# Adding the last expert's rows back on chip, and the final row norm split between ScalarE and VectorE

A Trainium2 kernel in raw Bass, reviewed for correctness before it was run.

## The reference

~~~python
import math
import jax, jax.numpy as jnp
from jax import lax
import numpy as np
D_MODEL = 1024
BATCH = 1
SEQ = 256
DEPTH = 2
DEC_BATCH = 8
DEC_SEQ = 8
PAST_LEN = 2048
PAGE_SIZE = 128
CHUNK = 128
D_A = D_MODEL // 2
CH_A = 128
G_A = D_A // CH_A
D_B = D_MODEL // 2
EXPAND_B = 128
H_B = D_B // EXPAND_B
DK_B = EXPAND_B
DV_B = D_B // H_B
HGRN_CHUNK = 64
SPLITS = [D_A, D_A, D_B, D_B, D_B, D_B, D_MODEL, D_MODEL]
IN_COLS = sum(SPLITS)
D_FF = ((8 * D_MODEL // 3 + 127) // 128) * 128
N_EXPERTS = 8
TOP_K = 2
N_DENSE = (DEPTH + 1) // 2
N_MOE = DEPTH // 2
EPS = 1e-6
kernel_name = "gmlp_hgrn2_gated_hybrid_step"
def rms_norm(x, g):
    xf = x.astype(jnp.float32)
    y = xf * lax.rsqrt(jnp.mean(xf * xf, axis=-1, keepdims=True) + EPS)
    return (y * g.astype(jnp.float32)).astype(x.dtype)
def layer_norm(x, g, b):
    xf = x.astype(jnp.float32)
    mu = jnp.mean(xf, axis=-1, keepdims=True)
    xc = xf - mu
    y = xc * lax.rsqrt(jnp.mean(xc * xc, axis=-1, keepdims=True) + EPS)
    return (y * g.astype(jnp.float32) + b.astype(jnp.float32)).astype(x.dtype)
def chunk_spatial_gate(u, v, w_s, b_s):
    bsz, L, _ = v.shape
    n = -(-L // CHUNK)
    pad = n * CHUNK - L
    vp = jnp.pad(v, ((0, 0), (0, pad), (0, 0))).reshape(bsz, n, CHUNK, G_A, CH_A)
    w = w_s * jnp.tril(jnp.ones((CHUNK, CHUNK), w_s.dtype))
    mixed = jnp.einsum('gts,bnsgc->bntgc', w, vp) + b_s.T[None, None, :, :, None]
    mixed = mixed.reshape(bsz, n * CHUNK, D_A)[:, :L]
    return u * mixed
def hgrn2_recurrence(q, logf, k, v, s0):
    bsz, L, H, _ = q.shape
    DV = v.shape[-1]
    C = math.gcd(L, HGRN_CHUNK)
    n = L // C
    def to_chunks(t):
        return t.reshape(bsz, n, C, H, t.shape[-1]).swapaxes(0, 1)
    causal = jnp.tril(jnp.ones((C, C), bool))[None, :, :, None, None]
    def step(S, inp):
        qc, gc, kc, vc = inp
        G = jnp.cumsum(gc, axis=1)
        o_inter = jnp.einsum('bthd,bhdv->bthv', qc * jnp.exp(G), S)
        decay = jnp.exp(jnp.where(causal, G[:, :, None] - G[:, None, :], -jnp.inf))
        scores = jnp.einsum('bthd,bshd,btshd->bhts', qc, kc, decay)
        o_intra = jnp.einsum('bhts,bshv->bthv', scores, vc)
        G_last = G[:, -1]
        k_dec = kc * jnp.exp(G_last[:, None] - G)
        S = jnp.exp(G_last)[..., None] * S + jnp.einsum('bshd,bshv->bhdv', k_dec, vc)
        return S, o_inter + o_intra
    S, o = lax.scan(step, s0, (to_chunks(q), to_chunks(logf), to_chunks(k), to_chunks(v)))
    return o.swapaxes(0, 1).reshape(bsz, L, H, DV), S
def token_mixer(xn, s0, lb, w_in, ln_v_g, ln_v_b, w_spatial, b_spatial, hgrn_norm_g,
                w_branch_a, w_branch_b, w_out):
    bsz, L, _ = xn.shape
    z = xn @ w_in
    cuts = list(np.cumsum(SPLITS)[:-1])
    u, v, q, fz, iz, gz, gate_a, gate_b = jnp.split(z, cuts, axis=-1)
    u = jax.nn.gelu(u, approximate=False)
    v = layer_norm(jax.nn.gelu(v, approximate=False), ln_v_g, ln_v_b)
    a = chunk_spatial_gate(u, v, w_spatial, b_spatial)
    logf = jnp.logaddexp(jnp.log(lb), jnp.log1p(-lb) + jax.nn.log_sigmoid(fz.astype(jnp.float32)))
    kf = -jnp.expm1(logf)
    qf = jax.nn.silu(q.astype(jnp.float32))
    shp = (bsz, L, H_B, DK_B)
    o, s_new = hgrn2_recurrence(qf.reshape(shp), logf.reshape(shp), kf.reshape(shp),
                                iz.astype(jnp.float32).reshape(bsz, L, H_B, DV_B), s0)
    o = o * lax.rsqrt(jnp.mean(o * o, axis=-1, keepdims=True) + EPS)
    o = o * hgrn_norm_g.astype(jnp.float32).reshape(H_B, DV_B)
    b = o.reshape(bsz, L, D_B).astype(xn.dtype) * jax.nn.silu(gz)
    merged = jax.nn.sigmoid(gate_a) * (a @ w_branch_a) + jax.nn.sigmoid(gate_b) * (b @ w_branch_b)
    return merged @ w_out, s_new, v
def swiglu(h, w_gate, w_up, w_down):
    return (jax.nn.silu(h @ w_gate) * (h @ w_up)) @ w_down
def moe_swiglu(h, router_w, w_gate, w_up, w_down):
    logits = (h @ router_w).astype(jnp.float32)
    top_v, top_i = lax.top_k(logits, TOP_K)
    gates = jax.nn.softmax(top_v, axis=-1)
    combine = jnp.sum(jax.nn.one_hot(top_i, N_EXPERTS, dtype=jnp.float32) * gates[..., None], axis=-2)
    combine = combine.astype(h.dtype)
    out = jnp.zeros_like(h)
    for e in range(N_EXPERTS):
        out = out + combine[..., e:e + 1] * swiglu(h, w_gate[e], w_up[e], w_down[e])
    return out
def trunk(x, s_in, collect_rows, params):
    (norm_mix_g, w_in, ln_v_g, ln_v_b, w_spatial, b_spatial, lower_bounds, hgrn_norm_g,
     w_branch_a, w_branch_b, w_out, norm_ffn_g, dense_w_gate, dense_w_up, dense_w_down,
     router_w, moe_w_gate, moe_w_up, moe_w_down, final_norm_g) = params
    lb_cum = jnp.cumsum(jax.nn.softmax(lower_bounds.astype(jnp.float32), axis=0), axis=0)
    lb_all = lb_cum - lb_cum[0:1]
    h = x
    states, rows = [], []
    for l in range(DEPTH):
        mix, s_new, v = token_mixer(rms_norm(h, norm_mix_g[l]), s_in[l], lb_all[l], w_in[l],
                                    ln_v_g[l], ln_v_b[l], w_spatial[l], b_spatial[l],
                                    hgrn_norm_g[l], w_branch_a[l], w_branch_b[l], w_out[l])
        h = h + mix
        hn = rms_norm(h, norm_ffn_g[l])
        if l % 2 == 0:
            i = l // 2
            h = h + swiglu(hn, dense_w_gate[i], dense_w_up[i], dense_w_down[i])
        else:
            i = l // 2
            h = h + moe_swiglu(hn, router_w[i], moe_w_gate[i], moe_w_up[i], moe_w_down[i])
        states.append(s_new)
        if collect_rows:
            rows.append(v)
    y = rms_norm(h, final_norm_g)
    new_rows = jnp.stack(rows) if collect_rows else None
    return y, jnp.stack(states), new_rows
def setup_inputs(seed: int = 0) -> dict:
    key = jax.random.key(seed)
    ks = jax.random.split(key, 24)
    f32 = jnp.float32
    def nrm(k, shape, scale):
        return jax.random.normal(k, shape, f32) * scale
    def gain(k, shape):
        return 1.0 + 0.05 * jax.random.normal(k, shape, f32)
    return {
        "x_prompt": nrm(ks[0], (BATCH, SEQ, D_MODEL), 1.0),
        "x_sample": nrm(ks[1], (DEC_BATCH, DEC_SEQ, D_MODEL), 1.0),
        "state_hgrn": nrm(ks[2], (DEPTH, DEC_BATCH, H_B, DK_B, DV_B), 0.5),
        "norm_mix_g": gain(ks[3], (DEPTH, D_MODEL)),
        "w_in": nrm(ks[4], (DEPTH, D_MODEL, IN_COLS), D_MODEL ** -0.5),
        "ln_v_g": gain(ks[5], (DEPTH, D_A)),
        "ln_v_b": nrm(ks[6], (DEPTH, D_A), 0.02),
        "w_spatial": nrm(ks[7], (DEPTH, G_A, CHUNK, CHUNK), CHUNK ** -0.5),
        "b_spatial": gain(ks[8], (DEPTH, G_A, CHUNK)),
        "lower_bounds": nrm(ks[9], (DEPTH, D_B), 0.5),
        "hgrn_norm_g": gain(ks[10], (DEPTH, D_B)),
        "w_branch_a": nrm(ks[11], (DEPTH, D_A, D_MODEL), D_A ** -0.5),
        "w_branch_b": nrm(ks[12], (DEPTH, D_B, D_MODEL), D_B ** -0.5),
        "w_out": nrm(ks[13], (DEPTH, D_MODEL, D_MODEL), D_MODEL ** -0.5),
        "norm_ffn_g": gain(ks[14], (DEPTH, D_MODEL)),
        "dense_w_gate": nrm(ks[15], (N_DENSE, D_MODEL, D_FF), D_MODEL ** -0.5),
        "dense_w_up": nrm(ks[16], (N_DENSE, D_MODEL, D_FF), D_MODEL ** -0.5),
        "dense_w_down": nrm(ks[17], (N_DENSE, D_FF, D_MODEL), D_FF ** -0.5),
        "router_w": nrm(ks[18], (N_MOE, D_MODEL, N_EXPERTS), D_MODEL ** -0.5),
        "moe_w_gate": nrm(ks[19], (N_MOE, N_EXPERTS, D_MODEL, D_FF), D_MODEL ** -0.5),
        "moe_w_up": nrm(ks[20], (N_MOE, N_EXPERTS, D_MODEL, D_FF), D_MODEL ** -0.5),
        "moe_w_down": nrm(ks[21], (N_MOE, N_EXPERTS, D_FF, D_MODEL), D_FF ** -0.5),
        "final_norm_g": gain(ks[22], (D_MODEL,)),
    }
def reference(x_prompt, x_sample, state_hgrn, norm_mix_g, w_in, ln_v_g, ln_v_b, w_spatial,
              b_spatial, lower_bounds, hgrn_norm_g, w_branch_a, w_branch_b, w_out, norm_ffn_g,
              dense_w_gate, dense_w_up, dense_w_down, router_w, moe_w_gate, moe_w_up,
              moe_w_down, final_norm_g):
    params = (norm_mix_g, w_in, ln_v_g, ln_v_b, w_spatial, b_spatial, lower_bounds, hgrn_norm_g,
              w_branch_a, w_branch_b, w_out, norm_ffn_g, dense_w_gate, dense_w_up, dense_w_down,
              router_w, moe_w_gate, moe_w_up, moe_w_down, final_norm_g)
    s_zero = jnp.zeros((DEPTH, x_prompt.shape[0], H_B, DK_B, DV_B), jnp.float32)
    y_prompt, s_prompt, _ = trunk(x_prompt, s_zero, False, params)
    y_sample, s_sample, v_rows = trunk(x_sample, state_hgrn.astype(jnp.float32), True, params)
    new_state_hgrn_prompt = s_prompt.astype(x_prompt.dtype)
    new_state_hgrn_sample = s_sample.astype(state_hgrn.dtype)
    new_state_chunk_v_sample = v_rows
    return (y_prompt, y_sample, new_state_hgrn_prompt, new_state_hgrn_sample, new_state_chunk_v_sample)
_drawn_inputs = setup_inputs
def setup_inputs(seed=0):
    import zlib
    import numpy as np
    out = dict(_drawn_inputs(seed))
    spreads = {}
    factors = {}
    for name, (base, spread) in spreads.items():
        noise = np.random.default_rng([zlib.crc32(name.encode()), seed]).standard_normal(out[name].shape)
        drawn = base * np.exp(spread * noise) if base else spread * noise
        out[name] = __import__('jax').numpy.asarray(drawn.astype(out[name].dtype))
    for name, factor in factors.items():
        out[name] = (out[name] * factor).astype(out[name].dtype)
    return out
~~~

## The kernel before

This version passed the check below.

Parts that the change does not touch are left out, as marked.

~~~python
import concourse.bass as bass
from concourse import mybir
from contextlib import ExitStack
def hybrid_trunk_program(nc, A, OUT):
    F = mybir.dt.float32
    R = mybir.dt.float32r
    I32 = mybir.dt.int32
    U32 = mybir.dt.uint32
    ALU = mybir.AluOpType
    ACT = mybir.ActivationFunctionType
    D = A["x_prompt"].shape[2]
    TP = A["x_prompt"].shape[1]
    NSEQ, LS = A["x_sample"].shape[0], A["x_sample"].shape[1]
    T = TP + NSEQ * LS
    LAYERS = A["w_in"].shape[0]
    KD = D // 128
    DA = A["ln_v_g"].shape[1]
    H = DA // 128
    FF = A["dense_w_gate"].shape[2]
    KF = FF // 128
    NE = A["router_w"].shape[2]
    TOK = [(0, 128), (128, 128), (256, 64)]
    NT = len(TOK)
    STAT = [(t0, 0) if sz == 128 else (t0 + sz - 128, 128 - sz) for t0, sz in TOK]
    CH = 64
    NPC = TP // CH
    PAIRS = TP // 128
    EPS = 1e-6
    LEVELS = [32, 16, 8, 4, 2, 1]
    COL = {"u": 0, "v": DA, "q": 2 * DA, "forget": 3 * DA, "value": 4 * DA, "out_gate": 5 * DA,
           "gate_a": 6 * DA, "gate_b": 6 * DA + D}
    CHUNK = 2048
    AHEAD = 3
    PIECE = CHUNK // 2
    RING = 2 * AHEAD
    BANKS = 4
# ... lines 37 to 63 left out
    MIX = [("forget", 0), ("forget", 1), ("q", 0), ("q", 1), ("value", 0), ("value", 1), ("v", 0), ("v", 1),
# ... lines 65 to 67 left out
    KCUT = [(0, 8), (8, 8), (16, KF - 16)]
    FFN = [(s, i) for i in range(KF // 2) for s in ("gate", "up")] + \
# ... lines 70 to 95 left out
    NDENSE = len(chunks)
    assert NDENSE % AHEAD == 0
    groups = [(512 * j, min(512, FF - 512 * j)) for j in range(-(-FF // 512))]
    ECH = []
# ... lines 100 to 106 left out
    NEC = len(ECH)
    assert NEC % AHEAD == 0
    NG = len(groups)
    closing = {(s, j): max(i for i, x in enumerate(ECH) if x[0] == s and x[1] == j)
               for s in ("gate", "up") for j in range(NG)}
    CAP = 128
# ... lines 113 to 142 left out
    NROW = 2 * LAYERS * KD + 2 * LAYERS * H
# ... lines 144 to 165 left out
    BLOCKS = -(-T // CAP)
    NMORE = (BLOCKS - 1) * NE
# ... lines 168 to 180 left out
    V = later("value", [128, NT, DA], F, o); o += 4 * NT * DA
# ... lines 182 to 187 left out
    Z = later("level_product", [128, H, T], F, o); o += W5
    e_at = o
    E = later("level_decay", [128, H, T], F, o); o += W5
    Q = later("query", [128, H, T], F, o); o += W5
    k_at = o
    K = later("key", [128, H, T], F, o); o += W5
    g_at = o
    G = later("log_decay", [128, H, T], F, o); o += W5
    kdt = later("key_decayed_tok", [128, NT, DA], F, o)
    o += 4 * NT * DA
    QE = later("query_decayed", [128, H, T], F, o); o += W5
# ... lines 199 to 211 left out
    hf = later("hidden", [128, 2, T], F, o + 8 * T)
    assert o + 16 * T <= nc.sbuf_usable_end
    o = region
    acc = later("sum_rows", [128, NT, D], F, o); o += 4 * NT * D
    hn = later("normed_rows", [128, NT, D], F, o); o += 4 * NT * D
    He = later("expert_hidden", [128, FF], F, o); o += 4 * FF
    heh = later("expert_hidden_high", [128, KF, CAP], R, o); o += 4 * KF * CAP
    hel = later("expert_hidden_low", [128, KF, CAP], R, o); o += 4 * KF * CAP
    assert o <= nc.sbuf_usable_end
    xeh = later("expert_in_high", [128, KD, CAP], R, xh_at)
    xel = later("expert_in_low", [128, KD, CAP], R, xl_at)
    sge = later("expert_silu", [128, 2, 512], F, xh_at + 4 * KD * CAP)
    assert 8 * KD * CAP + 4 * NT * CAP <= 4 * KD * T and 4 * T + 8 * D <= 4 * KD * T
    pick = later("pick", [128, NT, CAP], F, xh_at + 8 * KD * CAP)
    xrow = later("expert_rows", [128, D], F, m_at)
    Y = later("expert_out", [128, D], F, m_at + 4 * D)
    lo_ = xl_at + 4 * KD * CAP
    lg = later("logits", [128, NT, 8], F, lo_)
    top = later("top_values", [128, NT, 8], F, lo_ + 96)
# ... lines 231 to 245 left out
    HN = nc.dram_tensor("normed_rows_kept", (T + CAP, D), F, kind="Internal").ap()
    SUM = nc.dram_tensor("sum_rows_kept", (T + CAP, D), F, kind="Internal").ap()
    ctx = ExitStack()
    bank = [ctx.enter_context(nc.psum_tensor(f"bank{i}", [128, 512], F)) for i in range(8)]
    def sem(name):
        return ctx.enter_context(nc.semaphore(name))
# ... lines 252 to 354 left out
    heh_ready = sem("expert_hidden_high_ready")
    hel_ready = sem("expert_hidden_low_ready")
    idx_psum = sem("row_of_slot_psum")
    idx_ready = sem("row_of_slot_ready")
    kept = sem("row_of_slot_out_ready")
    hn_out = sem("normed_rows_out")
    xrow_in = sem("expert_rows_in")
    y_ready = sem("expert_out_ready")
    y_added = sem("expert_out_added")
    acc_in = [sem(f"sum_rows_in_{t}") for t in range(NT)]
    sum_psum = sem("residual_rows_psum")
    sum_done = sem("residual_rows_done")
    fsq_ready = sem("final_square_sum_ready")
    froot_ready = sem("final_root_ready")
    fout_ready = sem("final_rows_ready")
    y_out = sem("y_out")
    columns_ready = sem("slot_column_ready")
    shift_done = sem("slots_shifted")
    MB = mark_after[-1]
    OUTS = [(t, hf_) for t in range(NT) for hf_ in range(2)]
    DOWN_BANK = 6
    KEEP_AT, CHOOSE_AT, INDEX_AT = 1, 1, 2
    LAST_TURN, ROWS_TURN = 1, 3
    NKEEP = 3
    ROW_BANK = [0, 1, 2, 3, 5, 6]
    NO = len(OUTS)
    def width(i):
        return ECH[i % NEC][4] * ECH[i % NEC][6]
    def group_tiles(j):
        c0, cols = groups[j]
        return range(c0 // 128, (c0 + cols) // 128)
    def any_extra(eng):
        eng.wait_ge(table_ready, 1)
        return eng.value_load(full[0:1, NMORE:NMORE + 1], min_val=0, max_val=1) > 0
    def extra_block(eng, n):
        more = eng.value_load(full[0:1, bass.ds(n, 1)], min_val=0, max_val=1)
        item = eng.value_load(items[0:1, bass.ds(n, 1)], min_val=0, max_val=NMORE) + NE
        return more > 0, item
    def extra_blocks(eng, run):
        with eng.If(any_extra(eng)):
            with eng.Fori(0, NMORE) as n:
# ... lines 396 to 404 left out
    NLEV = len(LEVELS)
    GATES_AT, KEYS_AT, SUMS_AT, DECAYS_AT, DIAGONAL_AT, TURN_AT, SCORES_AT, LN_AT, MIX_AT = 2, 3, 4, 5, 6, 7, 7, 8, 10
    STATES_AT, OUT_AT, SAMPLE_AT, ONORM_AT, B_AT = 14, 15, 16, 20, 21
    SCORES = PAIRS + 1
    NSCORE = sum(SCORES if lv <= LS // 2 else PAIRS for lv in [0] + LEVELS)
# ... lines 410 to 416 left out
    P_MIX, P_FFN, P_LB, P_HG = 0, LAYERS * KD, 2 * LAYERS * KD, 2 * LAYERS * KD + LAYERS * H
    block = ctx.enter_context(nc.Block())
    @block.sync
    def _(sp):
        sp.dma_start(xt[:, 0:PAIRS, :], A["x_prompt"][0].rearrange("(t p) d -> p t d", p=128)).then_inc(x_in[0], 16)
        sp.dma_start(xt[0:64, PAIRS, :], A["x_sample"].rearrange("b j d -> (b j) d")).then_inc(x_in[1], 16)
        for n, (name, k) in enumerate((("norm_mix_g", KD), ("norm_ffn_g", KD), ("lower_bounds", H), ("hgrn_norm_g", H))):
            r = (P_MIX, P_FFN, P_LB, P_HG)[n]
            sp.dma_start(prow[r:r + LAYERS * k, :], A[name].rearrange("l (k p) -> (l k) p", p=128)).then_inc(rows_in, 16)
        for c, (src, kt, cols) in enumerate(chunks):
            for half in range(2):
                p = 2 * c + half
                ks = slice(half * (kt // 2), (half + 1) * (kt // 2))
                if p >= RING:
                    sp.wait_ge(low_done, p - RING + 1)
                sp.dma_start(raw[:, p % RING, 0:kt // 2 * cols].rearrange("p (k n) -> p k n", n=cols),
                             src[:, ks]).then_inc(raw_full[p % RING], 16)
        def load_expert(item, e):
            for i, (kind, j, part, k0, kt, c0, cols) in enumerate(ECH):
                for half in range(2):
                    p = 2 * i + half
                    sp.wait_ge(low_done, 2 * NEC * item + (2 * NDENSE + p - RING + 1))
                    sp.dma_start(raw[:, p % RING, 0:kt // 2 * cols].rearrange("p (k n) -> p k n", n=cols),
                                 rows(A["moe_w_" + kind][0, e], k0 + half * (kt // 2), kt // 2, c0, cols)).then_inc(
                                     raw_full[p % RING], 16)
        with sp.Fori(0, NE) as e:
            load_expert(e, e)
        extra_blocks(sp, lambda item, n: load_expert(item, n % NE))
        for t in range(NT):
            sp.wait_ge(fout_ready, t + 1)
            if t < PAIRS:
                sp.dma_start(OUT["y_prompt"][0, 128 * t:128 * t + 128, :], acc[:, t, :]).then_inc(y_out, 16)
            else:
                sp.dma_start(OUT["y_sample"].rearrange("b j d -> (b j) d"), acc[0:64, t, :]).then_inc(y_out, 16)
        sp.wait_ge(y_out, 16 * NT)
    @block.gpsimd
    def _(pool):
        links = [0]
        def link(ins):
# ... lines 456 to 496 left out
        nc.gpsimd.tensor_copy(r8[:].rearrange("p (b t) -> p b t", t=LS),
                              ident[0:LS, 0:LS].unsqueeze(1).broadcast_to([LS, NSEQ, LS])).then_inc(consts_ready, 1)
        def load_s0(L, hd):
            pool.dma_start(s0[hd][:], A["state_hgrn"][L, :, hd].rearrange("b p v -> p b v")).then_inc(s0_in[hd], 16)
        def spread_values(L, hd):
            values = V[0:64, PAIRS, 128 * hd:128 * hd + 128]
            nc.gpsimd.tensor_tensor(vex[:], values.unsqueeze(1).broadcast_to([64, NSEQ, 128]),
                                    bmask[:].unsqueeze(2).broadcast_to([64, NSEQ, 128]), ALU.mult).then_inc(vex_ready, 1)
        layer_params(0)
        pool.dma_start(rw[:], A["router_w"][0].rearrange("(k p) e -> p k e", p=128)).then_inc(router_in, 16)
        pool.wait_ge(consts_ready, 1)
        for L in range(LAYERS):
            pool.wait_ge(layer_in, 64 * (L + 1))
            for j, (_, sz) in enumerate(TOK):
                pool.wait_ge(vn_scaled, NT * L + j + 1)
                link(nc.gpsimd.tensor_tensor(vn[0:sz, j, :], vn[0:sz, j, :], lng[0:sz], ALU.mult))
                nc.gpsimd.tensor_tensor(vn[0:sz, j, :], vn[0:sz, j, :], lnb[0:sz], ALU.add).then_inc(vn_ready, 1)
            pool.wait_ge(vn_ready, NT * (L + 1))
            pool.dma_start(OUT["v_rows"][L].rearrange("b j c -> (b j) c"), vn[0:64, PAIRS, :]).then_inc(vrow_out, 16)
# ... lines 516 to 543 left out
        pool.dma_start(gfin[:], A["final_norm_g"].partition_broadcast(128)).then_inc(gfin_in, 16)
        pool.wait_ge(sum_done, NO)
        pool.dma_start(SUM[0:TP].rearrange("(t p) d -> p t d", p=128), acc[:, 0:PAIRS, :]).then_inc(y_added, 16)
        pool.dma_start(SUM[TP:T], acc[0:64, PAIRS, :]).then_inc(y_added, 16)
        pool.dma_start(SUM[T:T + CAP], acc[:, 0, :]).then_inc(y_added, 16)
        def gather():
            pool.indirect_dma_start(out=xrow[:], out_offset=None, in_=HN,
                                    in_offset=bass.IndirectOffsetOnAxis(ap=idx[:, 0:1], axis=0)).then_inc(xrow_in, 16)
        def scatter_add():
            pool.indirect_dma_start(out=SUM, out_offset=bass.IndirectOffsetOnAxis(ap=idx_s[:, 0:1], axis=0), in_=Y[:],
                                    in_offset=None, compute_op=ALU.add).then_inc(y_added, 16)
        def extra(item, n):
            chosen = pool.snap(pool.to_reg(item + 1))
            written = pool.snap(pool.to_reg(2 * item + (NO + 2)))
            pool.wait_ge(hn_out, 48)
            pool.wait_ge(idx_ready, chosen)
            gather()
            pool.wait_ge(hn_out, 48)
            pool.wait_ge(y_ready, written)
            scatter_add()
            pool.wait_ge(y_added, 16 * item + (16 * NKEEP + 16))
        pool.wait_ge(hn_out, 48)
        pool.wait_ge(idx_ready, 1)
        gather()
        for item in range(NE):
            if item + 1 < NE:
                pool.wait_ge(idx_ready, item + 2)
                gather()
            pool.wait_ge(y_added, 16 * (NKEEP + item))
            pool.wait_ge(y_ready, NO + 2 * item + 2)
            scatter_add()
        pool.wait_ge(y_added, 16 * (NKEEP + NE))
        extra_blocks(pool, extra)
        for t, (t0, sz) in enumerate(TOK):
            pool.dma_start(acc[0:sz, t, :], SUM[t0:t0 + sz]).then_inc(acc_in[t], 16)
    @block.scalar
    def _(act):
        links = [0]
        fn = nc.scalar.activation
        def link(ins):
            links[0] += 1
            ins.then_inc(act_link, 1)
            act.wait_ge(act_link, links[0])
        def split_high(c, half):
            n = piece_width(c)
            p = 2 * c + half
            act.wait_ge(raw_full[p % RING], 16 * (p // RING + 1))
            if p >= RING:
                act.wait_ge(pe_mark, mark_after[p - RING])
            fn(whi[:, p % RING, 0:n], raw[:, p % RING, 0:n], ACT.Copy).then_inc(high_done, 1)
        def square(n, j):
            if n == 0:
# ... lines 596 to 599 left out
            if 8 * n + j >= 2:
                act.wait_ge(summed, KD * n + j - 1)
            fn(sq[:, j % 2, :], h[:, j, :], ACT.Square).then_inc(squared, 1)
        def norm(n, parts=True):
            act.wait_ge(stat_psum, n + 1)
            if n:
                act.wait_ge(xn_ready, KD * n)
            fn(rcol[:], bank[4][:, 0:NT], ACT.Sqrt, bias=eps_t[:], scale=1.0 / D).then_inc(root_ready, 1)
            if parts:
                for j in range(KD):
                    act.wait_ge(xn_ready, KD * n + j + 1)
                    fn(xh[:, j, :], xn[:, j, :], ACT.Copy).then_inc(xh_ready, 1)
        def empties(L, sec, j, out, f, psz=128, cols=T, scale=1.0):
            b, mark = tile[(L, sec, j)][0:2]
            act.wait_ge(pe_mark, mark)
            fn(out, bank[b][0:psz, 0:cols], f, scale=scale).then_inc(act_emptied, 1)
        nc.scalar.preload_act_table(ACT.Sqrt)
        act.wait_ge(first_ready, 3)
# ... lines 618 to 629 left out
        for L in range(LAYERS):
# ... lines 631 to 738 left out
            if L % 2 == 0:
# ... lines 740 to 744 left out
                for i, (sec, part) in enumerate(FFN):
# ... lines 746 to 758 left out
                    if sec == "up":
                        for j in (0, 1):
                            act.wait_ge(dve_emptied, tile[(L, "up", 2 * part + j)][3])
                            fn(fh[:, 2 * part + j, :], hf[:, j, :], ACT.Copy).then_inc(hid_high, 1)
        norm(2 * LAYERS - 1, parts=False)
        act.wait_ge(pstate_out, 16 * LAYERS)
# ... lines 765 to 767 left out
        for n, (t, hf_) in enumerate(OUTS):
            act.wait_ge(sum_psum, n + 1)
            fn(acc[0:TOK[t][1], t, 512 * hf_:512 * hf_ + 512], bank[ROW_BANK[n]][0:TOK[t][1], :], ACT.Copy).then_inc(
                sum_done, 1)
        act.wait_ge(lgt_psum, 1)
        fn(lgt[:], bank[7][0:NE, 0:T], ACT.Copy).then_inc(lgt_ready, 1)
        for n, (t, hf_) in enumerate(OUTS):
            act.wait_ge(hn_psum, n + 1)
            fn(hn[0:TOK[t][1], t, 512 * hf_:512 * hf_ + 512], bank[ROW_BANK[n]][0:TOK[t][1], :], ACT.Copy).then_inc(
                y_ready, 1)
        act.wait_ge(y_ready, NO)
        act.dma_start(HN[0:TP].rearrange("(t p) d -> p t d", p=128), hn[:, 0:PAIRS, :]).then_inc(hn_out, 16)
        act.dma_start(HN[TP:T], hn[0:64, PAIRS, :]).then_inc(hn_out, 16)
        act.dma_start(HN[T:T + CAP], hn[:, 0, :]).then_inc(hn_out, 16)
        act.wait_ge(top_ready, 1)
        fn(g1[:, 0], g1[:, 0], ACT.Exp).then_inc(gap_top, 1)
        def expert_in_high(item):
            for hh in range(2):
                act.wait_ge(xg_psum, 2 * item + hh + 1)
                fn(xeh[:, 4 * hh:4 * hh + 4, :], bank[hh][:], ACT.Copy).then_inc(xg_high, 1)
        def hidden_high(item, j):
            ts = group_tiles(j)
            act.wait_ge(het_psum, NG * item + j + 1)
            fn(heh[:, ts[0]:ts[-1] + 1, :], bank[4 + j % 2][:, 0:128 * len(ts)], ACT.Copy).then_inc(heh_ready, 1)
        def high_of(item, i, half):
            n = piece_width(NDENSE + i % NEC)
            p = 2 * i + half
            act.wait_ge(raw_full[p % RING], 16 * (2 * NEC // RING) * item + 16 * (2 * NDENSE // RING + p // RING + 1))
            act.wait_ge(pe_mark, 2 * NEC * item + (MB + p - RING + 1))
            fn(whi[:, p % RING, 0:n], raw[:, p % RING, 0:n], ACT.Copy).then_inc(high_done, 1)
        def chunk(item, i, last, ahead):
            if i + AHEAD < last:
# ... lines 800 to 802 left out
            if kind == "gate" and closed:
                act.wait_ge(pe_mark, 2 * NEC * item + (MB + 2 * i + 2))
                if j >= 2:
                    act.wait_ge(he_ready, NG * item + (j - 1))
                fn(sge[:, j % 2, 0:cols], bank[2 * (j % 2)][:, 0:cols], ACT.Silu).then_inc(gate_emptied, 1)
            if i + AHEAD < last:
                high_of(item, i + AHEAD, 1)
            if kind == "up" and closed:
                if j:
                    hidden_high(item, j - 1)
            if kind == "down" and j == LAST_TURN:
                hidden_high(item, NG - 1)
            if kind == "down" and j == ROWS_TURN and ahead:
                expert_in_high(item + 1)
            if i == NEC - 1:
                act.wait_ge(pe_mark, 2 * NEC * item + (MB + 2 * NEC))
                act.wait_ge(kept, item + 1)
                for hh in range(2):
                    fn(Y[:, 512 * hh:512 * hh + 512], bank[DOWN_BANK + hh][:], ACT.Copy, scale=gate_s[:, 0:1]).then_inc(
                        y_ready, 1)
        def extra(item, n):
            for i in range(AHEAD):
                for half in range(2):
                    high_of(item, i, half)
            expert_in_high(item)
            for i in range(NEC):
                chunk(item, i, NEC, False)
        expert_in_high(0)
        with act.Fori(0, NE - 1) as e:
            for i in range(NEC):
                chunk(e, i, 2 * NEC, True)
        for i in range(NEC):
            chunk(NE - 1, i, NEC, False)
        extra_blocks(act, extra)
        for t, (_, sz) in enumerate(TOK):
            act.wait_ge(fsq_ready, t + 1)
            fn(rf[0:sz, t:t + 1], ssf[0:sz, t:t + 1], ACT.Sqrt, bias=eps_t[0:sz], scale=1.0 / D).then_inc(froot_ready, 1)
    @block.vector
    def _(dve):
        links = [0]
        v = nc.vector
        def link(ins):
            links[0] += 1
            ins.then_inc(dve_link, 1)
            dve.wait_ge(dve_link, links[0])
        def split_low(c, half):
# ... lines 849 to 851 left out
            v.tensor_tensor(wlo[:, p % RING, 0:n], raw[:, p % RING, 0:n],
                            whi[:, p % RING, 0:n].bitcast(F), ALU.subtract).then_inc(low_done, 1)
        def add_square(n, j):
            dve.wait_ge(squared, KD * n + j + 1)
# ... lines 856 to 859 left out
            else:
                dve.wait_ge(summed, KD * n + j)
                v.tensor_tensor(ssum[:], ssum[:], sq[:, j % 2, :], ALU.add).then_inc(summed, 1)
        def norm(n, parts=True):
            col = (P_FFN if n % 2 else P_MIX) + KD * (n // 2)
            dve.wait_ge(root_ready, n + 1)
            v.reciprocal(rcol[:], rcol[:]).then_inc(rinv_ready, 1)
            dve.wait_ge(spread_psum, n + 1)
            for j in range(KD + 1):
                if j < KD:
                    v.scalar_tensor_tensor(out=xn[:, j, :], in0=h[:, j, :], scalar=prm[:, col + j:col + j + 1],
                                           in1=bank[4][:, 0:T], op0=ALU.mult, op1=ALU.mult).then_inc(xn_ready, 1)
                if j and parts:
                    dve.wait_ge(xh_ready, KD * n + j)
                    v.tensor_tensor(xl[:, j - 1, :], xn[:, j - 1, :], xh[:, j - 1, :].bitcast(F),
                                    ALU.subtract).then_inc(xl_ready, 1)
        def waits_tile(L, sec, j):
            b, mark, _, _, _ = tile[(L, sec, j)]
            dve.wait_ge(pe_mark, mark)
            return bank[b]
        def add_residual(L, sec, j):
            b = waits_tile(L, sec, j)
            v.tensor_tensor(h[:, j, :], h[:, j, :], b[:, 0:T], ALU.add).then_inc(dve_emptied, 1)
        dve.wait_ge(prm_psum, 1)
        v.tensor_copy(prm[:], bank[7][:, 0:NROW]).then_inc(prm_ready, 1)
# ... lines 885 to 903 left out
        for L in range(LAYERS):
# ... lines 905 to 1099 left out
            if L % 2 == 0:
                norm(2 * L + 1)
                for i, (sec, part) in enumerate(FFN):
# ... lines 1103 to 1117 left out
                    if sec == "up":
                        for j in (0, 1):
                            dve.wait_ge(hid_high, 2 * part + j + 1)
                            v.tensor_tensor(fl[:, 2 * part + j, :], hf[:, j, :], fh[:, 2 * part + j, :].bitcast(F),
                                            ALU.subtract).then_inc(hid_low, 1)
        norm(2 * LAYERS - 1, parts=False)
        link(v.memset(lg[:], 0.0))
# ... lines 1125 to 1134 left out
        link(v.tensor_copy(topf[:], topi[:]))
        v.tensor_tensor(g1[:, 0], top[:, :, 1], top[:, :, 0], ALU.subtract).then_inc(top_ready, 1)
        row = iota[:, 0:NE].unsqueeze(1).broadcast_to([128, NT, NE])
        link(v.tensor_tensor(m1[:], row, topf[:, :, 0:1].broadcast_to([128, NT, NE]), ALU.is_equal))
        link(v.tensor_tensor(m2[:], row, topf[:, :, 1:2].broadcast_to([128, NT, NE]), ALU.is_equal))
        v.tensor_tensor(mk[:], m1[:], m2[:], ALU.add).then_inc(chosen_ready, 1)
        link(v.memset(slot[:], -1.0))
        dve.wait_ge(gap_top, 1)
# ... lines 1143 to 1154 left out
        link(v.tensor_scalar(slot[:, 0:PAIRS], slot[:, 0:PAIRS], -1.0, None, ALU.add))
        v.tensor_scalar(slot[0:64, PAIRS], slot[0:64, PAIRS], -1.0, None, ALU.add).then_inc(shift_done, 1)
        def choose(item, e, shifts=1):
            dve.wait_ge(shift_done, shifts)
# ... lines 1159 to 1164 left out
            for t, (_, sz) in enumerate(TOK):
                ins = v.tensor_scalar(pick[0:sz, t], iota[0:sz], cslot[0:sz, t:t + 1], None, ALU.is_equal)
            ins.then_inc(pick_ready, 1)
        def rows_of_slots(item):
            dve.wait_ge(idx_psum, item + 1)
            if not isinstance(item, int) or item:
                dve.wait_ge(kept, item)
            v.tensor_copy(gate[:], bank[DOWN_BANK][:, 1:2])
            v.tensor_tensor(idx[:], bank[DOWN_BANK][:, 0:1], own_row[:], ALU.add).then_inc(idx_ready, 1)
        def keep_rows(item):
            dve.wait_ge(idx_ready, item + 1)
            dve.wait_ge(y_added, 16 * item + 16 * NKEEP)
            v.tensor_copy(gate_s[:], gate[:])
            v.tensor_copy(idx_s[:], idx[:]).then_inc(kept, 1)
        def expert_in_low(item):
            for hh in range(2):
                dve.wait_ge(xg_high, 2 * item + hh + 1)
                v.tensor_tensor(xel[:, 4 * hh:4 * hh + 4, :].rearrange("p k s -> p (k s)"), bank[hh][:],
                                xeh[:, 4 * hh:4 * hh + 4, :].rearrange("p k s -> p (k s)").bitcast(F),
                                ALU.subtract).then_inc(xg_low, 1)
        def hidden_low(item, j):
            ts = group_tiles(j)
            dve.wait_ge(heh_ready, NG * item + j + 1)
            v.tensor_tensor(hel[:, ts[0]:ts[-1] + 1, :].rearrange("p k s -> p (k s)"), bank[4 + j % 2][:, 0:128 * len(ts)],
                            heh[:, ts[0]:ts[-1] + 1, :].rearrange("p k s -> p (k s)").bitcast(F),
                            ALU.subtract).then_inc(hel_ready, 1)
        def low_of(item, i, half):
            n = piece_width(NDENSE + i % NEC)
            p = 2 * i + half
            dve.wait_ge(high_done, 2 * NEC * item + (2 * NDENSE + p + 1))
            v.tensor_tensor(wlo[:, p % RING, 0:n], raw[:, p % RING, 0:n],
                            whi[:, p % RING, 0:n].bitcast(F), ALU.subtract).then_inc(low_done, 1)
        def chunk(item, i, last, ahead, e=None):
            if i + AHEAD < last:
                low_of(item, i + AHEAD, 0)
            kind, j, c0, cols = ECH[i][0], ECH[i][1], ECH[i][5], ECH[i][6]
            closed = i == closing.get((kind, j))
            if kind == "up" and closed:
                dve.wait_ge(pe_mark, 2 * NEC * item + (MB + 2 * i + 2))
                dve.wait_ge(gate_emptied, NG * item + (j + 1))
                v.tensor_tensor(He[:, c0:c0 + cols], bank[1 + 2 * (j % 2)][:, 0:cols], sge[:, j % 2, 0:cols],
                                ALU.mult).then_inc(he_ready, 1)
            if i + AHEAD < last:
                low_of(item, i + AHEAD, 1)
            if kind == "up" and closed:
                if j:
                    hidden_low(item, j - 1)
                if j == KEEP_AT:
                    keep_rows(item)
                if j == CHOOSE_AT and ahead:
                    choose(item + 1, item + 1)
                if j == INDEX_AT and ahead:
                    rows_of_slots(item + 1)
            if kind == "down" and j == LAST_TURN:
                hidden_low(item, NG - 1)
            if kind == "down" and j == ROWS_TURN and ahead:
                expert_in_low(item + 1)
        choose(0, 0)
        rows_of_slots(0)
        expert_in_low(0)
        for n in range(1, BLOCKS - 1):
            link(v.tensor_scalar(fullf[:, 0, NE * n:NE * n + NE], fullf[:, 0, 0:NE], -float(CAP * n), None, ALU.add))
        link(v.tensor_scalar(fullf[:, 1], fullf[:, 0], float(CAP), None, ALU.is_gt))
        link(v.memset(fullf[:, 0], 1.0))
        link(v.tensor_tensor_scan(fullf[:, 2], fullf[:, 0], fullf[:, 1], 0.0, ALU.mult, ALU.add))
        link(v.tensor_tensor(fullf[:, 2], fullf[:, 2], fullf[:, 1], ALU.subtract))
        link(v.tensor_copy(full[:, 0:NMORE], fullf[:, 1]))
# ... lines 1232 to 1238 left out
        with dve.If(any_extra(dve)):
            with dve.Fori(1, BLOCKS) as b:
                dve.wait_ge(pick_ready, NE)
                dve.wait_ge(shift_done, b)
                v.tensor_scalar(slot[:], slot[:], -float(CAP), None, ALU.add).then_inc(shift_done, 1)
                with dve.Fori(0, NE) as e:
                    more, item = extra_block(dve, b * NE + e - NE)
                    with dve.If(more):
                        choose(item, e, b + 1)
                        rows_of_slots(item)
                        for i in range(AHEAD):
                            for half in range(2):
                                low_of(item, i, half)
                        expert_in_low(item)
                        for i in range(NEC):
                            chunk(item, i, NEC, False)
                        dve.wait_ge(y_ready, 2 * item + (NO + 2))
                        v.memset(cgate[:], 0.0)
        dve.wait_ge(gfin_in, 16)
        def square_rows(t, sz):
            dve.wait_ge(acc_in[t], 16)
            v.tensor_tensor_reduce(out=He[0:sz, 0:D], in0=acc[0:sz, t], in1=acc[0:sz, t], scale=1.0, scalar=0.0,
                                   op0=ALU.mult, op1=ALU.add, accum_out=ssf[0:sz, t:t + 1]).then_inc(fsq_ready, 1)
        square_rows(0, TOK[0][1])
        for t, (_, sz) in enumerate(TOK):
            if t + 1 < NT:
                dve.wait_ge(fsq_ready, t + 1)
                square_rows(t + 1, TOK[t + 1][1])
            dve.wait_ge(froot_ready, t + 1)
            link(v.reciprocal(rf[0:sz, t:t + 1], rf[0:sz, t:t + 1]))
            v.scalar_tensor_tensor(out=acc[0:sz, t], in0=acc[0:sz, t], scalar=rf[0:sz, t:t + 1], in1=gfin[0:sz],
                                   op0=ALU.mult, op1=ALU.mult).then_inc(fout_ready, 1)
    @block.tensor
    def _(pe):
        mm = nc.tensor.matmul
        def opens(L, sec, t):
            b, _, _, _, prev = tile[(L, sec, t)]
            if prev:
                pe.wait_ge(emptied_sem(tile[prev][2]), tile[prev][3])
            return bank[b]
        def products(L, sec, c, tiles, first, last, mh, ml, k0=0, ready=None, between=None):
            _, kt, cols = chunks[c]
            for half in range(2):
# ... lines 1282 to 1285 left out
                for n, t in enumerate(tiles):
# ... lines 1287 to 1296 left out
                    if last and half or n == len(tiles) - 1:
                        ins.then_inc(pe_mark, 1)
        def products_as_normed(L, sec, c, tiles, ns):
            _, kt, cols = chunks[c]
            for half in range(2):
# ... lines 1302 to 1306 left out
                for q in range(kt // 2):
# ... lines 1308 to 1315 left out
                    for n in range(len(tiles)):
                        ins = mm(b[n][:, 0:T], whi[:, p % RING, w[n]], xl[:, k, :], start=False, stop=k == KD - 1)
                        if k == KD - 1 or k == kt // 2 - 1 and n == len(tiles) - 1:
                            ins.then_inc(pe_mark, 1)
        def row_products(L, sec, c, part):
            for half in range(2):
# ... lines 1322 to 1360 left out
        for L in range(LAYERS):
# ... lines 1362 to 1372 left out
            for i, (sec, part) in enumerate(MIX):
# ... lines 1374 to 1452 left out
                if i == OUT_AT:
                    pe.wait_ge(state_ready, NPC * (L + 1))
                    for hd in range(H):
# ... lines 1456 to 1459 left out
                        for n in range(1, NPC):
                            S = (S12 if n - 1 < 2 else S34)[:, (n - 1) % 2]
# ... lines 1462 to 1530 left out
        def rows_of_slots(item, emptied_items):
            pe.wait_ge(pick_ready, item + 1)
            pe.wait_ge(y_ready, 2 * emptied_items + NO)
            for t, (_, sz) in enumerate(TOK):
                ins = mm(bank[DOWN_BANK][:, 0:2], pick[0:sz, t, :], pair[0:sz, t, :], start=t == 0, stop=t == NT - 1)
            ins.then_inc(idx_psum, 1)
        def expert_rows_turned(item):
            pe.wait_ge(xrow_in, 16 * item + 16)
            if isinstance(item, int) and not item:
                pe.wait_ge(y_ready, NO)
            else:
                pe.wait_ge(he_ready, NG * item - 1)
            for kk in range(KD):
                ins = nc.tensor.transpose(bank[kk // 4][:, 128 * (kk % 4):128 * (kk % 4) + 128],
# ... lines 1545 to 1547 left out
        def hidden_rows_turned(item, j):
            pe.wait_ge(he_ready, NG * item + (j + 1))
            if j >= 2:
                pe.wait_ge(hel_ready, NG * item + (j - 1))
            for n, t in enumerate(group_tiles(j)):
                ins = nc.tensor.transpose(bank[4 + j % 2][:, 128 * n:128 * n + 128], He[:, 128 * t:128 * t + 128], ident[:])
            ins.then_inc(het_psum, 1)
        def chunk(item, i, ahead):
            kind, j, part, k0, kt, c0, cols = ECH[i]
            if kind == "down" and j == 0:
                pe.wait_ge(y_ready, 2 * item + NO)
                if ahead:
                    pe.wait_ge(idx_ready, item + 2)
            for half in range(2):
                p = 2 * i + half
                pe.wait_ge(low_done, 2 * NEC * item + (2 * NDENSE + p + 1))
                if kind != "down" and part == 0 and half == 0 and j > 1:
                    pe.wait_ge(gate_emptied if kind == "gate" else he_ready, NG * item + (j - 1))
                for q in range(kt // 2):
                    kk = k0 + half * (kt // 2) + q
                    if kind == "down":
                        if kk % 4 == 0:
                            pe.wait_ge(hel_ready, NG * item + (kk // 4 + 1))
                        for hh in range(2):
                            w = slice(q * cols + 512 * hh, q * cols + 512 * hh + 512)
                            mm(bank[DOWN_BANK + hh][:], heh[:, kk, :], whi[:, p % RING, w], start=kk == 0, stop=False)
                            mm(bank[DOWN_BANK + hh][:], heh[:, kk, :], wlo[:, p % RING, w], start=False, stop=False)
                            ins = mm(bank[DOWN_BANK + hh][:], hel[:, kk, :], whi[:, p % RING, w], start=False,
                                     stop=kk == KF - 1)
                    else:
                        if j == 0 and kk % 4 == 0:
                            pe.wait_ge(xg_low, 2 * item + (kk // 4 + 1))
                        b = bank[(kind == "up") + 2 * (j % 2)]
                        w = slice(q * cols, (q + 1) * cols)
                        mm(b[:, 0:cols], xeh[:, kk, :], whi[:, p % RING, w], start=kk == 0, stop=False)
                        mm(b[:, 0:cols], xeh[:, kk, :], wlo[:, p % RING, w], start=False, stop=False)
                        ins = mm(b[:, 0:cols], xel[:, kk, :], whi[:, p % RING, w], start=False, stop=kk == KD - 1)
                ins.then_inc(pe_mark, 1)
            if kind == "up" and i == closing[(kind, j)]:
                if j:
                    hidden_rows_turned(item, j - 1)
                if j == INDEX_AT and ahead:
                    rows_of_slots(item + 1, item)
            if kind == "down" and j == LAST_TURN:
                hidden_rows_turned(item, NG - 1)
            if kind == "down" and j == ROWS_TURN and ahead:
                expert_rows_turned(item + 1)
        def extra(item, n):
            rows_of_slots(item, item)
            expert_rows_turned(item)
            for i in range(NEC):
                chunk(item, i, False)
        rows_of_slots(0, 0)
        expert_rows_turned(0)
        with pe.Fori(0, NE - 1) as e:
            for i in range(NEC):
                chunk(e, i, True)
# ... lines 1605 to 1608 left out
_OUTS = {"y_prompt": (1, 256, 1024), "y_sample": (8, 8, 1024), "prompt_state": (2, 1, 4, 128, 128),
         "sample_state": (2, 8, 4, 128, 128), "v_rows": (2, 8, 8, 512)}
def kernel(**inputs):
# ... lines 1612 to 1616 left out
    for name, a in inputs.items():
        arrays["in_" + name] = np.ascontiguousarray(a)
        ins[name] = nc.dram_tensor("in_" + name, a.shape, mybir.dt.float32, kind="ExternalInput").ap()
    for name, shape in _OUTS.items():
        outs[name] = nc.dram_tensor("out_" + name, shape, mybir.dt.float32, kind="ExternalOutput").ap()
# ... lines 1622 to 1625 left out
~~~

## The change

The last expert's output, and that of any overflow block, no longer goes to DRAM by scatter-add. The running sums are reloaded into `acc` while that expert still computes. Its scaled rows are split into high and low fp32r parts, multiplied by the transposed one-hot `pick`, and added to `acc` straight from PSUM. The final square sums are shared between ScalarE and VectorE, and the row tiles are finished in the order 1, 0, 2, so the tail after the last matmul becomes shorter.

~~~diff
--- before.py
+++ after.py
@@ -217,8 +217,12 @@
     He = later("expert_hidden", [128, FF], F, o); o += 4 * FF
     heh = later("expert_hidden_high", [128, KF, CAP], R, o); o += 4 * KF * CAP
     hel = later("expert_hidden_low", [128, KF, CAP], R, o); o += 4 * KF * CAP
     assert o <= nc.sbuf_usable_end
+    pick_t = later("pick_turned", [128, T], R, region + 4 * NT * D)
+    yh = later("last_out_high", [128, D], R, region + 4 * NT * D + 4 * T)
+    yl = later("last_out_low", [128, D], R, region + 4 * NT * D + 4 * T + 4 * D)
+    assert 4 * T + 8 * D <= 4 * NT * D
     xeh = later("expert_in_high", [128, KD, CAP], R, xh_at)
     xel = later("expert_in_low", [128, KD, CAP], R, xl_at)
     sge = later("expert_silu", [128, 2, 512], F, xh_at + 4 * KD * CAP)
     assert 8 * KD * CAP + 4 * NT * CAP <= 4 * KD * T and 4 * T + 8 * D <= 4 * KD * T
@@ -360,8 +364,15 @@
     hn_out = sem("normed_rows_out")
     xrow_in = sem("expert_rows_in")
     y_ready = sem("expert_out_ready")
     y_added = sem("expert_out_added")
+    half_down = sem("expert_out_first_half_psum")
+    pickt_psum = sem("pick_turned_psum")
+    pickt_ready = sem("pick_turned_ready")
+    yl_ready = sem("last_out_low_ready")
+    back_psum = sem("rows_back_psum")
+    back_added = sem("rows_back_added")
+    sums_final = sem("sum_rows_final")
     acc_in = [sem(f"sum_rows_in_{t}") for t in range(NT)]
     sum_psum = sem("residual_rows_psum")
     sum_done = sem("residual_rows_done")
     fsq_ready = sem("final_square_sum_ready")
@@ -375,8 +386,11 @@
     DOWN_BANK = 6
     KEEP_AT, CHOOSE_AT, INDEX_AT = 1, 1, 2
     LAST_TURN, ROWS_TURN = 1, 3
     NKEEP = 3
+    PICK_AT = 5
+    BACK = [(t, hf_) for hf_ in range(2) for t in range(NT)]
+    ENDS = [1, 0, 2]
     ROW_BANK = [0, 1, 2, 3, 5, 6]
     NO = len(OUTS)
     def width(i):
         return ECH[i % NEC][4] * ECH[i % NEC][6]
@@ -441,10 +455,10 @@
                                      raw_full[p % RING], 16)
         with sp.Fori(0, NE) as e:
             load_expert(e, e)
         extra_blocks(sp, lambda item, n: load_expert(item, n % NE))
-        for t in range(NT):
-            sp.wait_ge(fout_ready, t + 1)
+        for n, t in enumerate(ENDS):
+            sp.wait_ge(fout_ready, n + 1)
             if t < PAIRS:
                 sp.dma_start(OUT["y_prompt"][0, 128 * t:128 * t + 128, :], acc[:, t, :]).then_inc(y_out, 16)
             else:
                 sp.dma_start(OUT["y_sample"].rearrange("b j d -> (b j) d"), acc[0:64, t, :]).then_inc(y_out, 16)
@@ -553,30 +567,24 @@
             pool.indirect_dma_start(out=SUM, out_offset=bass.IndirectOffsetOnAxis(ap=idx_s[:, 0:1], axis=0), in_=Y[:],
                                     in_offset=None, compute_op=ALU.add).then_inc(y_added, 16)
         def extra(item, n):
             chosen = pool.snap(pool.to_reg(item + 1))
-            written = pool.snap(pool.to_reg(2 * item + (NO + 2)))
             pool.wait_ge(hn_out, 48)
             pool.wait_ge(idx_ready, chosen)
             gather()
-            pool.wait_ge(hn_out, 48)
-            pool.wait_ge(y_ready, written)
-            scatter_add()
-            pool.wait_ge(y_added, 16 * item + (16 * NKEEP + 16))
         pool.wait_ge(hn_out, 48)
         pool.wait_ge(idx_ready, 1)
         gather()
-        for item in range(NE):
-            if item + 1 < NE:
-                pool.wait_ge(idx_ready, item + 2)
-                gather()
+        for item in range(NE - 1):
+            pool.wait_ge(idx_ready, item + 2)
+            gather()
             pool.wait_ge(y_added, 16 * (NKEEP + item))
             pool.wait_ge(y_ready, NO + 2 * item + 2)
             scatter_add()
-        pool.wait_ge(y_added, 16 * (NKEEP + NE))
-        extra_blocks(pool, extra)
+        pool.wait_ge(y_added, 16 * (NKEEP + NE - 1))
         for t, (t0, sz) in enumerate(TOK):
             pool.dma_start(acc[0:sz, t, :], SUM[t0:t0 + sz]).then_inc(acc_in[t], 16)
+        extra_blocks(pool, extra)
     @block.scalar
     def _(act):
         links = [0]
         fn = nc.scalar.activation
@@ -813,9 +821,24 @@
             if kind == "down" and j == LAST_TURN:
                 hidden_high(item, NG - 1)
             if kind == "down" and j == ROWS_TURN and ahead:
                 expert_in_high(item + 1)
-            if i == NEC - 1:
+            if kind == "down" and j == PICK_AT and not ahead:
+                nc.scalar.preload_act_table(ACT.Sqrt)
+                if not isinstance(item, int):
+                    act.wait_ge(back_psum, NO * item - NO * (NE - 1))
+                act.wait_ge(pickt_psum, item - (NE - 2))
+                fn(pick_t[:], bank[0][:, 0:T], ACT.Copy).then_inc(pickt_ready, 1)
+            if i == NEC - 1 and not ahead:
+                act.wait_ge(kept, item + 1)
+                for hh in range(2):
+                    if hh == 0:
+                        act.wait_ge(half_down, item + 1)
+                    else:
+                        act.wait_ge(pe_mark, 2 * NEC * item + (MB + 2 * NEC))
+                    fn(yh[:, 512 * hh:512 * hh + 512], bank[DOWN_BANK + hh][:], ACT.Copy, scale=gate_s[:, 0:1]).then_inc(
+                        y_ready, 1)
+            if i == NEC - 1 and ahead:
                 act.wait_ge(pe_mark, 2 * NEC * item + (MB + 2 * NEC))
                 act.wait_ge(kept, item + 1)
                 for hh in range(2):
                     fn(Y[:, 512 * hh:512 * hh + 512], bank[DOWN_BANK + hh][:], ACT.Copy, scale=gate_s[:, 0:1]).then_inc(
@@ -833,10 +856,15 @@
                 chunk(e, i, 2 * NEC, True)
         for i in range(NEC):
             chunk(NE - 1, i, NEC, False)
         extra_blocks(act, extra)
-        for t, (_, sz) in enumerate(TOK):
-            act.wait_ge(fsq_ready, t + 1)
+        act.wait_ge(sums_final, 1)
+        for t in ENDS:
+            sz = TOK[t][1]
+            if t:
+                link(fn(He[0:sz, D:2 * D], acc[0:sz, t], ACT.Square, accum_out=ssf[0:sz, t:t + 1]))
+            else:
+                act.wait_ge(fsq_ready, 1)
             fn(rf[0:sz, t:t + 1], ssf[0:sz, t:t + 1], ACT.Sqrt, bias=eps_t[0:sz], scale=1.0 / D).then_inc(froot_ready, 1)
     @block.vector
     def _(dve):
         links = [0]
@@ -1170,11 +1198,11 @@
             if not isinstance(item, int) or item:
                 dve.wait_ge(kept, item)
             v.tensor_copy(gate[:], bank[DOWN_BANK][:, 1:2])
             v.tensor_tensor(idx[:], bank[DOWN_BANK][:, 0:1], own_row[:], ALU.add).then_inc(idx_ready, 1)
-        def keep_rows(item):
+        def keep_rows(item, ahead):
             dve.wait_ge(idx_ready, item + 1)
-            dve.wait_ge(y_added, 16 * item + 16 * NKEEP)
+            dve.wait_ge(y_added, 16 * item + 16 * NKEEP if ahead else 16 * (NE - 1 + NKEEP))
             v.tensor_copy(gate_s[:], gate[:])
             v.tensor_copy(idx_s[:], idx[:]).then_inc(kept, 1)
         def expert_in_low(item):
             for hh in range(2):
@@ -1193,8 +1221,20 @@
             p = 2 * i + half
             dve.wait_ge(high_done, 2 * NEC * item + (2 * NDENSE + p + 1))
             v.tensor_tensor(wlo[:, p % RING, 0:n], raw[:, p % RING, 0:n],
                             whi[:, p % RING, 0:n].bitcast(F), ALU.subtract).then_inc(low_done, 1)
+        def rows_back(item):
+            for hh in range(2):
+                hs = slice(512 * hh, 512 * hh + 512)
+                dve.wait_ge(y_ready, 2 * item + (NO + hh + 1))
+                v.scalar_tensor_tensor(out=yl[:, hs], in0=bank[DOWN_BANK + hh][:], scalar=gate_s[:, 0:1],
+                                       in1=yh[:, hs].bitcast(F), op0=ALU.mult, op1=ALU.subtract).then_inc(yl_ready, 1)
+            for n, (t, hf_) in enumerate(BACK):
+                sz, hs = TOK[t][1], slice(512 * hf_, 512 * hf_ + 512)
+                if hf_ == 0:
+                    dve.wait_ge(acc_in[t], 16)
+                dve.wait_ge(back_psum, NO * item - NO * (NE - 1) + (n + 1))
+                v.tensor_tensor(acc[0:sz, t, hs], acc[0:sz, t, hs], bank[n][0:sz, :], ALU.add).then_inc(back_added, 1)
         def chunk(item, i, last, ahead, e=None):
             if i + AHEAD < last:
                 low_of(item, i + AHEAD, 0)
             kind, j, c0, cols = ECH[i][0], ECH[i][1], ECH[i][5], ECH[i][6]
@@ -1209,17 +1249,19 @@
             if kind == "up" and closed:
                 if j:
                     hidden_low(item, j - 1)
                 if j == KEEP_AT:
-                    keep_rows(item)
+                    keep_rows(item, ahead)
                 if j == CHOOSE_AT and ahead:
                     choose(item + 1, item + 1)
                 if j == INDEX_AT and ahead:
                     rows_of_slots(item + 1)
             if kind == "down" and j == LAST_TURN:
                 hidden_low(item, NG - 1)
             if kind == "down" and j == ROWS_TURN and ahead:
                 expert_in_low(item + 1)
+            if i == NEC - 1 and not ahead:
+                rows_back(item)
         choose(0, 0)
         rows_of_slots(0)
         expert_in_low(0)
         for n in range(1, BLOCKS - 1):
@@ -1251,21 +1293,19 @@
                                 low_of(item, i, half)
                         expert_in_low(item)
                         for i in range(NEC):
                             chunk(item, i, NEC, False)
-                        dve.wait_ge(y_ready, 2 * item + (NO + 2))
+                        dve.wait_ge(back_added, NO * item - NO * (NE - 2))
                         v.memset(cgate[:], 0.0)
         dve.wait_ge(gfin_in, 16)
-        def square_rows(t, sz):
-            dve.wait_ge(acc_in[t], 16)
-            v.tensor_tensor_reduce(out=He[0:sz, 0:D], in0=acc[0:sz, t], in1=acc[0:sz, t], scale=1.0, scalar=0.0,
-                                   op0=ALU.mult, op1=ALU.add, accum_out=ssf[0:sz, t:t + 1]).then_inc(fsq_ready, 1)
-        square_rows(0, TOK[0][1])
-        for t, (_, sz) in enumerate(TOK):
-            if t + 1 < NT:
-                dve.wait_ge(fsq_ready, t + 1)
-                square_rows(t + 1, TOK[t + 1][1])
-            dve.wait_ge(froot_ready, t + 1)
+        dve.wait_ge(back_added, NO)
+        v.memset(ssf[:], 0.0).then_inc(sums_final, 1)
+        dve.wait_ge(sums_final, 1)
+        v.tensor_tensor_reduce(out=He[:, 0:D], in0=acc[:, 0], in1=acc[:, 0], scale=1.0, scalar=0.0, op0=ALU.mult,
+                               op1=ALU.add, accum_out=ssf[:, 0:1]).then_inc(fsq_ready, 1)
+        for n, t in enumerate(ENDS):
+            sz = TOK[t][1]
+            dve.wait_ge(froot_ready, n + 1)
             link(v.reciprocal(rf[0:sz, t:t + 1], rf[0:sz, t:t + 1]))
             v.scalar_tensor_tensor(out=acc[0:sz, t], in0=acc[0:sz, t], scalar=rf[0:sz, t:t + 1], in1=gfin[0:sz],
                                    op0=ALU.mult, op1=ALU.mult).then_inc(fout_ready, 1)
     @block.tensor
@@ -1573,8 +1613,10 @@
                             mm(bank[DOWN_BANK + hh][:], heh[:, kk, :], whi[:, p % RING, w], start=kk == 0, stop=False)
                             mm(bank[DOWN_BANK + hh][:], heh[:, kk, :], wlo[:, p % RING, w], start=False, stop=False)
                             ins = mm(bank[DOWN_BANK + hh][:], hel[:, kk, :], whi[:, p % RING, w], start=False,
                                      stop=kk == KF - 1)
+                            if kk == KF - 1 and hh == 0:
+                                ins.then_inc(half_down, 1)
                     else:
                         if j == 0 and kk % 4 == 0:
                             pe.wait_ge(xg_low, 2 * item + (kk // 4 + 1))
                         b = bank[(kind == "up") + 2 * (j % 2)]
@@ -1591,8 +1633,22 @@
             if kind == "down" and j == LAST_TURN:
                 hidden_rows_turned(item, NG - 1)
             if kind == "down" and j == ROWS_TURN and ahead:
                 expert_rows_turned(item + 1)
+            if kind == "down" and j == PICK_AT and not ahead:
+                pe.wait_ge(he_ready, NG * item + (NG - 1))
+                for t, (t0, sz) in enumerate(TOK):
+                    ins = nc.tensor.transpose(bank[0][:, t0:t0 + sz], pick[0:sz, t, :], ident[0:sz, 0:sz])
+                ins.then_inc(pickt_psum, 1)
+            if i == NEC - 1 and not ahead:
+                pe.wait_ge(pickt_ready, item - (NE - 2))
+                for n, (t, hf_) in enumerate(BACK):
+                    t0, sz = TOK[t]
+                    hs = slice(512 * hf_, 512 * hf_ + 512)
+                    pe.wait_ge(yl_ready, 2 * item - 2 * (NE - 1) + (hf_ + 1))
+                    mm(bank[n][0:sz, :], pick_t[:, t0:t0 + sz], yh[:, hs], start=True, stop=False)
+                    ins = mm(bank[n][0:sz, :], pick_t[:, t0:t0 + sz], yl[:, hs], start=False, stop=True)
+                    ins.then_inc(back_psum, 1)
         def extra(item, n):
             rows_of_slots(item, item)
             expert_rows_turned(item)
             for i in range(NEC):
~~~

## The check

The check is the build for the chip, then a run in the instruction-level simulator with its race detector on. The run must end, and the outputs must be finite and agree with the reference within bounds. The ways it can end:

A. it passes
B. a data race: two accesses to the same memory (SBUF, PSUM or DRAM) that nothing orders, a PSUM bank conflict among them
C. a semaphore race: a wait that different increments can meet, or an increment or clear that is not ordered with a wait and can change what the wait sees
D. deadlock or hang: instructions wait on each other for ever, whether the build finds the cycle, the simulator stops, or the run times out
E. NaN or inf turns up in an output or on the way
F. wrong values: finite, but they differ from the reference by more than the check allows
G. a read of memory that was never written or still holds another tile's data, or an access out of bounds
H. the build refuses the kernel: no space, an operand or instruction that the hardware rules do not allow, or a check of the builder such as low-precision accumulation
I. the chip stops the program with an error

## The review, before the run

Numbers used: T=320, NT=3, NO=6, NE=8, NG=6, KF=22. From the visible slicing, the eleven `down` chunks appear to be j=0..10, two k-tiles each.

**Aliased SBUF.** `pick_t`, `yh` and `yl` lie over `hn` and take 1280+4096+4096 = 9472 of 12288 bytes. The last readers of `hn` are the three `hn_out` DMAs. GpSimd waits `hn_out` 48 before the first gather. The chain then runs `xrow_in`, PE, `xg_psum`, ScalarE and `xg_high`, VectorE, so every new writer is ordered after those reads.

**Reload of `acc`.** GpSimd waits `y_added` for 16·(3+7)=160. That covers three SUM stores and seven scatters, and nothing increments it afterwards. `keep_rows` for item 7 also needs 160, and the constant stays right in overflow blocks, which no longer scatter. VectorE waits `acc_in[t]` before adding to each tile.

**PSUM banks.**
- Bank 0 takes the `pick` transposes after `he_ready` reaches NG·item+5, so group 4 has left banks 0 and 1. Group 5 (banks 2 and 3) was waited for in `hidden_rows_turned` at j=1.
- Banks 4 and 5 are free because the k-tile 20 matmul waited `hel_ready` NG·item+6.
- The first return product overwrites bank 0 only after `pickt_ready`.
- Banks 6 and 7 now have a second reader, VectorE in `rows_back`. It reads each half after ScalarE's `y_ready` increment. PE waits both `yl_ready` counts before any later write there.
- `half_down` sits on the `stop` matmul of bank 6. Meanwhile PE writes only bank 7.

**Counts, item 7.** `half_down` reaches 8. `pickt_psum` and `pickt_ready` give 7−6=1. `y_ready` waits are NO+15 and NO+16. `yl_ready` waits are 1 and 2, and `back_psum` waits are 1 to 6. For item 8 they become 2, NO+17 and NO+18, 3 and 4, and 7 to 12. The `back_added` wait is 48−36=12, which matches two items.

**Deadlock.** ScalarE's pick copy follows its high splits for chunk i+3. Those need `pe_mark` only up to the current chunk, which PE passes before transposing. PE then continues without needing the copy until the last chunk. VectorE writes both `yl` halves before it waits on `back_psum`. No cycle.

**Reuse in overflow blocks.** ScalarE waits `back_psum` 6·item−42 before rewriting `pick_t`, and therefore before `yh`. VectorE consumed all six products before `choose` rewrites `pick`. PE's `pick_ready` wait then orders its writes to banks 0–5 after VectorE's reads. `gate_s` is rewritten only after both engines have read it. The gather's write of `xrow` and its read of `idx` stay guarded by `idx_ready`.

**Layout and numerics.** `pick[0:sz, t, :]` transposes to [128, sz], so `pick_t` as stationary operand gives tokens × 512 columns. Zero rows of `pick` leave unchosen tokens alone. Empty slots have gate 0 on finite rows. The one-hot is exact in fp32r, and high plus low recovers the product closely. All three operands are written as R by compute engines. Each VectorE instruction has one PSUM input.

**Final norm.** `ssf` is cleared, and both engines wait `sums_final` before writing different columns. ScalarE's scratch is `He[0:sz, D:2*D]` and VectorE's is `He[:, 0:D]`, both inside 2816 columns. PE's reads of `He` ended before `het_psum`. `link` orders the accumulator write before the Sqrt. `froot_ready`, `fout_ready` and the output DMAs all follow `ENDS`. In-place scaling of tile 0 waits for `fsq_ready` through the Sqrt, and that of tile 1 for ScalarE's own Square.

**Least trust.** The second reader of banks 6 and 7 and the reuse of banks 0–5 in overflow blocks deserve the least trust. Both depend on transitive order through PE and on VectorE completing in order, which the existing `pick_ready` and `idx_ready` increments already rely on. A smaller doubt is seven more semaphores against the 256 on the core, of which some are reserved, since most declarations are hidden. The `accum_out` form on ScalarE is another, though the clear makes either accumulation meaning safe.

A 86%, B 5%, C 1%, D 2%, E 1%, F 2%, G 1%, H 2%, I 0%.

Forecast: A

## The result

The version passed the check. It also gave the right result on a Trainium2 chip.

## Which parts matter

Each of these was run through the same check:

- the change without its part at lines 1255 to 1595 (from `dve.wait_ge(y_ready, 2 * item + (NO + 2))`) of the kernel before: deadlocked ("DeadlockException: Deadlock detected! / simulate(): machine quiescent with 36 timeline(s) still parked — deadlock: /   core 0 I-13412: parked on DeviceAcquire { device: Engine { engine: PE, component: WAIT_STAGE }, role: OTHER, parts: DeviceParts { mask: 65535, mode: 0 } }")

## Why

The change passes because each buffer or bank it takes over is handed on by a semaphore wait or by one engine's program order, and the new counts meet their waits.

**The handshake around `pick_t`.** Within the last expert, ScalarE's wait `act.wait_ge(pickt_psum, item - (NE - 2))` stands in the chunk where `j == PICK_AT`. PE's three transposes, ending in `ins.then_inc(pickt_psum, 1)`, stand at the end of the same chunk on PE.

By the sizes (KD=8, CHUNK=2048), `ECH` should hold 22 gate and up chunks and 11 down chunks, though its lines are left out. `PICK_AT` is then i=27, and ScalarE has already split weights up to i=30. PE needs nothing newer to reach its transposes. PE asks for `pickt_ready` only at `i == NEC - 1`. No cycle forms.

The run with a part left out bears on this. The removed range takes in VectorE's `back_added` wait for overflow blocks, its new final norm with the `sums_final` increment, the `half_down` increment, PE's transposes with their `pickt_psum` increment, and the return products. ScalarE's new waits and those in VectorE's `rows_back` stayed. Followed in code order, ScalarE then parks at `pickt_psum`, and its splits for chunks 31 and 32 come later in its stream. VectorE waits on `high_done` for those splits. PE, after chunk 30, waits on `low_done`. The tool text shows a PE instruction parked, which fits, but names no semaphore. Had ScalarE passed there, `half_down`, `back_psum` and `sums_final` would have been further waits without an increment.

A similar slip would be to put PE's transposes after a down chunk later than j=8 while ScalarE still waits at j=5 (not run).

**Banks 6 and 7.** ScalarE reads bank 6 after `half_down`, which is attached to the last matmul into that bank, while PE still writes bank 7. For item 7 the count is 8, since every expert increments it once. VectorE reads each bank only after `dve.wait_ge(y_ready, 2 * item + (NO + hh + 1))`, that is, after ScalarE's read of that bank. PE waits `yl_ready` 1 and 2 among its return products, before any later matmul into banks 6 and 7. Taking one `y_ready` count too few would let ScalarE and VectorE read one bank at once (not run).

**Banks 0 to 5.** The transposes overwrite bank 0 after `he_ready` NG·item+5. That wait is already covered: `hidden_rows_turned(item, NG - 1)` at j=1 waited for NG·item+6. Return products go into six banks, one accumulation group each, opened with `start=True`. The first follows `pickt_ready`, so bank 0 has been copied out.

**`acc`.** GpSimd waits for 16·(3+7)=160 on `y_added` before it reloads the sums, so all seven scatters have landed. VectorE waits `acc_in[t]` before the first addition to each tile. A reload one scatter early could lose expert 6's rows (not run).

**`hn` storage.** `pick_t`, `yh` and `yl` take 9472 of its 12288 bytes. Its stores to `HN` finish before the first gather, and everything that writes the new tiles comes after that gather.

**Final norm.** `sums_final` follows both the additions and the clear of `ssf`. ScalarE, VectorE and the output DMAs all walk `ENDS`, so `froot_ready` and `fout_ready` count the same tiles.

**Not settled.** An overflow block needs an expert with more than 128 rows, while 640 choices over 8 experts average 80. Nothing printed says whether the inputs caused one. The counts for item 8 (`back_added` 12, `back_psum` 7 to 12) were worked out by reading only. The left-out part was removed whole, so the run does not test its pieces one by one.

## On a chip

The version also gave the right result on a Trainium2 chip. The Trainium skill's page on PSUM says colliding accesses to one bank and quadrant are not arbitrated and can return wrong data, so the handover of banks 6 and 7 was a fair thing to confirm there. If no expert exceeded 128 rows in that run, the overflow path stays open on the chip as well; this rests on the code (`CAP = 128`).

## The review in hindsight

The forecast was right. The deciding step was the deadlock paragraph: "Those need `pe_mark` only up to the current chunk, which PE passes before transposing. PE then continues without needing the copy until the last chunk." It placed ScalarE's wait and PE's transposes in code order and saw that PE reaches them on weights already split. The run with the PE side removed deadlocked, which fits that reading but does not test the order itself.

One real gap: the review counts the overflow blocks carefully and puts them under least trust, yet never asks whether the check would enter them. With 640 choices over 8 experts and `CAP = 128`, an average of 80 rows suggests it may not, so a pass says little about that path. Its step on the `he_ready` wait at `PICK_AT` was right; the wait at j=1 that it mentions for group 5 already covers banks 0 and 1 as well.

## What to carry to other kernels

When a change adds a wait in the middle of an engine's weight-preparation stream, count how far ahead that engine has prepared and check that the producer of the awaited value gets there on that much alone. With PE's new increments removed and ScalarE's waits kept, this kernel deadlocked. When a second engine starts to read a PSUM bank, find the wait that keeps it off until the first reader is done and the wait that holds the next matmul there, since the Trainium skill's PSUM page says the hardware does not arbitrate.
